# A change to a kernel

A Trainium2 kernel in raw Bass for eight cores. Each change is traced through the code before it is run; then its result is given, and at the end why.

## The inputs

From the reference program:

~~~python
D_MODEL = 1024
BATCH = 2
SEQ = 8192
DEPTH = 1
ATTN_HEADS = 8
HEAD_DIM = 64
ATTN_W = ATTN_HEADS * HEAD_DIM
MOBA_BLOCK = 256
MOBA_TOPK = 3
Q_CHUNK = 64
POOL_GROUPS = 4
POOL_GROUP_W = 128
POOL_W = POOL_GROUPS * POOL_GROUP_W
POOL_WINDOWS = (2, 4, 8, 16)
NUM_BUCKETS = 32
MAX_DISTANCE = 128
D_FF = 2816
CONV_W = 3
EPS = 1e-6
IN_W = 3 * ATTN_W + POOL_W + 2 * D_MODEL
def setup_inputs(seed: int = 0) -> dict:
    key = jax.random.key(seed)
    ks = jax.random.split(key, 20)
    L, D = DEPTH, D_MODEL
    nrm = lambda k, shape, s: jax.random.normal(k, shape, jnp.float32) * s
    return {
        "x": nrm(ks[0], (BATCH, SEQ, D), 1.0),
        "c": nrm(ks[1], (BATCH, D), 1.0),
        "ada_w": nrm(ks[2], (L, D, 6 * D), 0.1 * D ** -0.5),
        "ada_b": nrm(ks[3], (L, 6 * D), 0.02),
        "norm1_g": 1.0 + nrm(ks[4], (L, D), 0.05),
        "w_in": nrm(ks[5], (L, D, IN_W), D ** -0.5),
        "q_norm_g": 1.0 + nrm(ks[6], (L, HEAD_DIM), 0.05),
        "k_norm_g": 1.0 + nrm(ks[7], (L, HEAD_DIM), 0.05),
        "rel_bias": nrm(ks[8], (NUM_BUCKETS, ATTN_HEADS), 0.5),
        "pool_w": nrm(ks[9], (L, POOL_GROUPS, POOL_GROUP_W, POOL_GROUP_W), POOL_GROUP_W ** -0.5),
        "pool_scale": 1.0 + nrm(ks[10], (L, POOL_W), 0.1),
        "w_branch_attn": nrm(ks[11], (L, ATTN_W, D), ATTN_W ** -0.5),
        "w_branch_pool": nrm(ks[12], (L, POOL_W, D), POOL_W ** -0.5),
        "w_out": nrm(ks[13], (L, D, D), D ** -0.5),
        "norm2_g": 1.0 + nrm(ks[14], (L, D), 0.05),
        "w_up": nrm(ks[15], (L, D, 2 * D_FF), D ** -0.5),
        "conv_w": nrm(ks[16], (L, CONV_W, 2 * D_FF), CONV_W ** -0.5),
        "conv_b": nrm(ks[17], (L, 2 * D_FF), 0.02),
        "w_down": nrm(ks[18], (L, D_FF, D), D_FF ** -0.5),
    }
~~~

## The kernel

This version passes the check below. Parts that the changes do not touch are left out, as marked.

~~~python
import numpy as np
import ml_dtypes
from contextlib import ExitStack
import concourse.bass as bass
import concourse.mybir as mybir
from concourse.bass_utils import run_bass_kernel_spmd
F32 = mybir.dt.float32
BF16 = mybir.dt.bfloat16
AF = mybir.ActivationFunctionType
ALU = mybir.AluOpType
AX = mybir.AxisListType
NEG = -30000.0
# ... lines 13 to 17 left out
def build_nc():
    nc = bass.Bass("TRN2", target_bir_lowering=False)
    din = lambda n, s, d=F32: nc.dram_tensor(n, list(s), d, kind="ExternalInput").ap()
# ... lines 21 to 30 left out
    traw_d = din("traw", [128, 8, 388])
    cmask_d = din("cmask", [128, 388])
    rb31_d = din("rb31", [128, 8])
# ... lines 34 to 61 left out
    with st:
        arena = st.enter_context(nc.sbuf_tensor("arena", [128, ARENA_KB * 256], F32))
# ... lines 64 to 153 left out
        TK = Alloc(205, 206)
        kms = [TK([4, n], F32) for n in (28, 4)]
# ... lines 156 to 159 left out
        Tnear = T2([8, 388], F32)
        Vld = T2([64 * 64], BF16)
        T2([252], F32)
        cmask = T2([388], F32)
        rb31 = T2([8], F32)
# ... lines 165 to 185 left out
        h2T = Alloc(145.5, 177.75)([8, 8, 258], BF16)
# ... lines 187 to 237 left out
        NPOS = len(order)
# ... lines 239 to 244 left out
        for pos in range(NPOS):
# ... lines 246 to 254 left out
        gates_after = lambda pos: gate_step[pos] if pos < NPOS else gate_tail[0:2] if pos == NPOS else gate_tail[2:]
        assert len(gate_tail) == 8
        km1_s, kmp_s = sem("kms"), sem("kmp")
        nsq_s, nsum_s, nrs0_s, nrs_s, kn_s = (sem(n) for n in ("norm_sq", "norm_sum", "norm_rs0", "norm_rs", "norm_done"))
        v_s, p_s, sg_s = (sem(n) for n in ("v_done", "p_done", "sg_done"))
        grp, last_grp = {}, {}
# ... lines 261 to 276 left out
        for pos, wt in enumerate(order):
# ... lines 278 to 283 left out
            last_grp[pos] = len(freed) - 1
# ... lines 285 to 289 left out
        for pos in range(NPOS + 2):
            if pos >= 2 and order[pos - 2] < 64:
                ct_no["k", pos - 2] = len(ct_no)
            if 1 <= pos <= NPOS and (own(order[pos - 1]) or order[pos - 1] >= 64):
# ... lines 294 to 305 left out
        mm_s, ctmm_s, ct_s = (sem(n) for n in ("proj_mm", "kq_tr", "kq_copied"))
# ... lines 307 to 320 left out
        tab_in = [sem("%s_in" % n) for n in ("validb", "notown", "tnear", "traw_rest")]
# ... lines 322 to 337 left out
            e.wait_ge(sg_s, sg_no[sl, 8 * half + 6] + 1)
            e.dma_start(out=SGS_v[:, 8 * half:8 * half + 8, sl * 256:(sl + 1) * 256], in_=sgst[:, 8 * half:8 * half + 8]).then_inc(sgs_out[half], 16)
        def sync_proj(e):
            e.dma_start(out=cT, in_=cT_d).then_inc(cT_in, 16)
            for i in range(16):
                half, kt = i // 8, i % 8
                e.dma_start(out=adaw[kt][:, half * 1024:(half + 1) * 1024], in_=adaw_v[kt, :, half * 1024:(half + 1) * 1024]).then_inc((adaw2_in if half else adaw_in)[kt], 16)
                if i == 2:
                    e.dma_start(out=g1c, in_=g1c_d).then_inc(g1c_in, 16)
                    e.dma_start(out=ada1c, in_=ada1c_d).then_inc(ada1c_in, 16)
                    e.dma_start(out=gkcol, in_=gkcol_d).then_inc(gk_in, 16)
                    e.dma_start(out=gqcol, in_=gqcol_d).then_inc(gq_in, 16)
                    e.dma_start(out=hflag, in_=hflag_d).then_inc(hflag_in, 16)
                if i in (8, 14, 15):
                    sync_x(e, (8, 14, 15).index(i))
            for pos in range(3, 7):
                sync_x(e, pos)
            for pos in range(NPOS + 3):
                if pos + 7 < NPOS:
                    sync_x(e, pos + 7)
                if pos == NPOS - 4:
                    for i, (dst, src) in enumerate(((validb, validb_d), (notown, notown_d))):
                        e.dma_start(out=dst, in_=src).then_inc(tab_in[i], 16)
                if pos == 2:
                    e.wait_ge(mod0_s, 16)
                    e.wait_ge(ident_s, 1)
                    e.dma_start(out=Kaug0[64:96], in_=onehot_d).then_inc(k1_in[0], 16)
                if 1 <= pos <= NPOS:
                    wt = order[pos - 1]
                    if wt < 64 and wt == kv_last[wt // 4]:
                        g = wt // 4
                        e.wait_ge(v_s, v_no[pos - 1] + 1)
                        e.dma_start(out=VS_v[:, :, g * 256:(g + 1) * 256], in_=Vst[g % 2]).then_inc(vst_out[g % 2], 16)
                if 2 <= pos <= NPOS + 1:
                    wt = order[pos - 2]
                    if wt < 64 and wt % 8 == 7:
                        sl = wt // 8
                        e.wait_ge(ct_s, ct_no["q", pos - 2] + 1)
                        e.dma_start(out=QS_v[:, :, sl * 256:(sl + 1) * 256], in_=Qst[sl % 2]).then_inc(qst_out[sl % 2], 16)
                    if wt == 65:
                        e.wait_ge(ct_s, ct_no["q", pos - 2] + 1)
                        e.dma_start(out=QS_v[:, :, 2048:2064], in_=Qsth).then_inc(qsth_out, 16)
                if pos >= 3:
                    wt = order[pos - 3]
                    if wt < 64 and wt == kv_last[wt // 4]:
                        g = wt // 4
                        e.wait_ge(ct_s, ct_no["k", pos - 3] + 1)
                        e.dma_start(out=KS_v[:, :, g * 512:(g + 1) * 512], in_=Kst[g % 2]).then_inc(kst_out[g % 2], 16)
                if 1 <= pos <= NPOS:
                    for sl, gt in gate_step[pos - 1]:
                        if sl == 8:
                            e.wait_ge(sg_s, sg_no[8, 0] + 1)
                            e.dma_start(out=SGS_v[:, :, 2048:2064], in_=sgsh).then_inc(sgsh_out, 16)
                        elif gt % 8 == 6:
# ... lines 392 to 401 stand in the diff
            e.wait_ge(qsth_out, 16)
            e.dma_start(out=Qaug0[0:64, 0:QT], in_=QS[0]).then_inc(qa_in[0], 16)
            sync_kmean(e, 0)
            for i in range(2):
                e.wait_ge(kst_out[i], 112)
            e.dma_start(out=Kaug0[0:64, 0:56 * 128], in_=KS[0, :, 0:56 * 128]).then_inc(ka_in[0], 16)
            for i in range(2):
                e.wait_ge(vst_out[i], 112)
            e.wait_ge(hb_s, NPOS)
            e.dma_start(out=Vld[:, 0:56 * 64], in_=VS[0, :, 0:56 * 64]).then_inc(vld_in, 16)
        def sync_kmean(e, i):
            b0, b1 = ((0, 28), (28, 32))[i]
            kmT4 = kmeanT[0:64].rearrange("p (hp two) b -> p hp two b", two=2)
            e.wait_ge(kmp_s, i + 1)
            if i:
                e.wait_ge(gate1_s, 1)
            e.dma_start(out=kmT4[:, :, 0, b0:b1], in_=kmp[i][0:64]).then_inc(kmt_in, 16)
            e.dma_start(out=kmT4[:, :, 1, b0:b1], in_=kmp[i][64:128]).then_inc(kmt_in, 16)
        def tensor_mod(e, half):
            e.wait_ge(mod0_s, 8 * half + 8)
            for ct in range(8 * half, 8 * half + 8):
                mm = e.matmul(bank(5, 1, off=ct), lhsT=aacc0[:, ct * 128:(ct + 1) * 128], rhs=onesm[:, 0:1], start=True, stop=True)
            mm.then_inc(modmm_s, 1)
        def tensor_tr_h(e, pos):
            e.wait_ge(hb_s, pos + 1)
            if pos >= 2:
                e.wait_ge(hT_s, pos - 1)
            for k in range(8):
                tr = e.transpose(bank16(tr_bank(pos))[:, k * 128:(k + 1) * 128], hb[pos % 3][:, k * 128:(k + 1) * 128], ident_bf)
            tr.then_inc(tr_s, 1)
        def tensor_free(e, gi):
            if gi >= 4:
                e.wait_ge(*freed[gi - 4])
        def tensor_gates(e, sl, gt):
            gi = grp["g", (sl, gt)]
            zb = RING[gi % 4]
            tensor_free(e, gi)
            if sl == 8:
                e.wait_ge(hTh_s, 2)
                for g in range(16):
                    for k in range(8):
                        mm = e.matmul(bank(zb, 16, off=g * 16), lhsT=Wg[:, k, g * 128:(g + 1) * 128], rhs=hTh[:, k, :], start=k == 0, stop=k == 7)
            else:
                for u in range(2):
                    for k in range(8):
                        mm = e.matmul(bank(zb, 256, off=u * 256), lhsT=Wg[:, k, (gt + u) * 128:(gt + u + 1) * 128], rhs=hTg[sl % 2][:, k, :],
                                      start=k == 0, stop=k == 7)
            mm.then_inc(mm_s, 1)
        def tensor_proj(e, kind, pos, W, col):
            gi = grp[kind, pos]
            zb = RING[gi % 4]
            hv = hT_of(pos)
            tensor_free(e, gi)
            for k in range(8):
                mm = e.matmul(bank(zb), lhsT=hv[:, k, :], rhs=W[:, k, col:col + 512], start=k == 0, stop=k == 7)
            mm.then_inc(mm_s, 1)
        def tensor_tr_kq(e, kind, pos):
            n = ct_no[kind, pos]
            src = knp[pos % 3] if kind == "k" else qnp[pos % 2]
# ... lines 461 to 463 left out
            if kind == "k":
                for hp in range(4):
                    tr = e.matmul(bank(4 + hp // 2, 129, off=hp % 2 * 129), lhsT=src[:, hp * 128:(hp + 1) * 128], rhs=idones[:, 0:129],
                                  start=True, stop=True)
            else:
                for hp in range(4):
                    tr = e.transpose(bank16(4)[:, hp * 128:(hp + 1) * 128], src[:, hp * 128:(hp + 1) * 128], ident_bf)
            tr.then_inc(ctmm_s, 1)
        def tensor_projections(e):
# ... lines 473 to 476 left out
            for pos in range(NPOS + 2):
                if pos + 1 < NPOS:
                    tensor_tr_h(e, pos + 1)
                if pos < NPOS:
# ... lines 481 to 497 left out
                if pos == NPOS:
# ... lines 499 to 505 left out
                if 1 <= pos <= NPOS and has_q(pos - 1):
# ... lines 507 to 520 left out
        def scalar_nsq(e, kind, pos):
            gi = grp[kind, pos]
            ni = norm_no[kind, pos]
            e.wait_ge(mm_s, gi + 1)
# ... lines 525 to 527 left out
        def scalar_v(e, pos):
# ... lines 529 to 531 left out
            e.wait_ge(mm_s, gi + 1)
# ... lines 533 to 536 left out
        def scalar_p(e, pos):
            wt = order[pos]
            gi = grp["p", pos]
            dst = p_own[:, 2 * (wt // 8) + wt % 8 - 6, :] if wt < 64 else p_halo[:, wt - 64, :]
            e.wait_ge(mm_s, gi + 1)
            e.copy(dst, bank(RING[gi % 4])).then_inc(p_s, 1)
# ... lines 543 to 568 left out
        def scalar_gates(e, sl, gt):
            gi = grp["g", (sl, gt)]
            zb = RING[gi % 4]
            e.wait_ge(mm_s, gi + 1)
# ... lines 573 to 578 left out
        def scalar_projections(e):
# ... lines 580 to 582 left out
            for pos in range(NPOS + 2):
                if pos + 4 < NPOS:
                    scalar_xsq(e, pos + 4)
                if pos < NPOS:
# ... lines 587 to 600 left out
                if 1 <= pos <= NPOS and has_q(pos - 1):
                    scalar_qT(e, pos - 1)
        def scalar_kmean(e, i):
            e.wait_ge(km1_s, i + 1)
            e.activation(out=kmp[i], in_=kms[i], func=AF.Copy, scale=gk256).then_inc(kmp_s, 1)
# ... lines 606 to 641 left out
        def vector_hT(e, pos):
            wt = order[pos]
            e.wait_ge(tr_s, pos + 1)
            if not own(wt):
                if pos >= 2:
                    e.wait_ge(mm_s, last_grp[pos - 2] + 1)
                if pos in (18, 19):
                    e.wait_ge(hTh_s, pos - 17)
            elif wt >= 16:
                e.wait_ge(mm_s, grp["g", (wt // 8 - 2, 14)] + 1)
            dst = hT_of(pos)
            for k in range(8):
                v = e.tensor_scalar(out=dst[:, k, :], in0=bank16(tr_bank(pos))[:, k * 128:(k + 1) * 128], scalar1=G1c[:, k:k + 1], scalar2=mod1c[:, k:k + 1],
# ... lines 655 to 661 left out
        def vector_nmul(e, kind, pos):
# ... lines 663 to 666 left out
            dst = (knp if kind == "k" else qnp)[pos % nb]
# ... lines 668 to 671 left out
            e.tensor_tensor(out=dst.rearrange("p (h d) -> p h d", d=64), in0=bank(RING[gi % 4]).rearrange("p (h d) -> p h d", d=64),
                            in1=sm.unsqueeze(2).to_broadcast([128, 8, 64]), op=ALU.mult).then_inc(kn_s, 1)
        def vector_projections(e):
            vector_hT(e, 0)
            for pos in range(NPOS + 1):
                if pos == order.index(55) + 6:
                    vector_kmean(e, 0)
                gates = any(gate_step[p] for p in (pos - 1, pos) if 0 <= p < NPOS)
                if not gates and pos + 1 < NPOS:
# ... lines 681 to 687 left out
                if gates and pos + 1 < NPOS:
                    vector_hT(e, pos + 1)
                if gates and pos + 3 < NPOS:
                    vector_xscale(e, pos + 3)
                if pos == NPOS:
# ... lines 693 to 705 left out
        def vector_kmean(e, i):
# ... lines 707 to 709 left out
            e.tensor_tensor(out=kms[i], in0=ksv[:, :, :, 0], in1=ksv[:, :, :, 1], op=ALU.add).then_inc(km1_s, 1)
# ... lines 711 to 747 left out
        def gpsimd_projections(e):
            for pos in range(NPOS):
                if pos + 4 < NPOS:
# ... lines 751 to 763 left out
        for s in range(8):
            ok = [g for g in range((first_unit[s] + 2) // 3, 48) if 3 * g + 1 < first_unit[s + 1] - 1]
            near_group.append(0 if s == 0 else next(g for g in ok if place(g) - 1 not in fin_at | {HALO_AT}))
        slot_id = lambda h, s: 9 * h + (s if s < 5 else s + 1)
        items = []
        n_unit = n_bias = 0
        for h in range(8):
            units = []
            for s in range(8):
                far = [n for n in range(4 * s + 2)]
                own_b, at = 4 * s + 3, 3 * near_group[s] - first_unit[s]
                seq = [(n, "far") for n in far[:at]] + [(own_b, "own"), (own_b - 1, "adj")] + [(n, "far") for n in far[at:]]
                units += [(s, n, kind, slot_id(h, s), i == 0, i == len(seq) - 1) for i, (n, kind) in enumerate(seq)]
            groups = [units[i:i + 3] for i in range(0, len(units), 3)]
            groups.insert(HALO_AT, None)
            for p, us in enumerate(groups):
                it = dict(kind="grp" if us else "halo", h=h, p=p, units=us, e=len(items), unit0=n_unit, bias0=n_bias)
                it["sp"] = it["e"] % 2
                n_unit += len(us) if us else 1
                n_bias += sum(u[2] != "far" for u in us) if us else 1
                it.update(unit1=n_unit, bias1=n_bias)
                it["lo"] = 128 if us and us[0][2] == "own" else 0
                items.append(it)
        n_exp = len(items)
        head_end = {h: 49 * h + 49 for h in range(8)}
        GATE_PE = {17: "a", 19: "b", 42: "Ta", 44: "Tb", 46: "Tc"}
        GATE_DVE = {18: (0,), 19: (1,), 24: (2,), 25: (3,), 26: (4,), 27: (5,), 32: (6,), 33: (7,), 34: (8, 9), 35: (10,), 36: (11, 12), 43: (13,), 45: (14,), 46: (15,)}
        ROW_HEADS = (2, 3, 4, 5)
        ADA_PE = {33: 0, 35: 1}
        ADA_DVE = {33: 0, 37: 1}
        out_bank = lambda slot: 6 + slot % 2
        def sync_head(e, h):
            hb_ = h % 2
            if h >= 2:
                e.wait_ge(pv_s, head_end[h - 2])
            e.dma_start(out=Qaug[hb_][0:64, 0:QT], in_=QS[h]).then_inc(qa_in[hb_], 16)
            e.dma_start(out=Kaug[hb_][0:64], in_=KS[h]).then_inc(ka_in[hb_], 16)
            if h >= 1:
                e.wait_ge(vaug_s, 4 * h)
            e.dma_start(out=Vld, in_=VS[h]).then_inc(vld_in, 16)
        def sync_ada(e, h, k):
            i = h - 1
            if k >= 2:
                e.wait_ge(*((ada_s, 8 * i + 1) if k == 2 else (adat_s, 7 * i + k - 2)))
            elif i:
                e.wait_ge(adat_s, 7 * i - 1 + k)
            e.dma_start(out=ada2[k % 2], in_=adaw_v[k, :, ADA[h] * 1024:(ADA[h] + 1) * 1024]).then_inc(ada_in[k % 2], 16)
        def sync_mod_row(e, i):
            e.wait_ge(arow_s, 2 * i + 2)
            e.dma_start(out=MODS[i:i + 1], in_=modrow[0:1]).then_inc(mods_out, 16)
        def sync_mod_cols(e):
            e.wait_ge(mods_out, 64)
            e.dma_start(out=mod2c.rearrange("p (i k) -> p i k", k=8), in_=MODS.rearrange("i (k p) -> p i k", p=128), allow_slow_non_contiguous=True).then_inc(mod2_in, 16)
            e.dma_start(out=ada2c, in_=ada2c_d).then_inc(ada2c_in, 16)
# ... lines 818 to 823 stand in the diff
                e.wait_ge(vst_out[i], 128)
            e.dma_start(out=Vld[:, 56 * 64:64 * 64], in_=VS[0, :, 56 * 64:64 * 64]).then_inc(vlast_in, 16)
            for i in range(2):
                e.wait_ge(kst_out[i], 128)
            e.dma_start(out=Kaug0[0:64, 56 * 128:64 * 128], in_=KS[0, :, 56 * 128:64 * 128]).then_inc(klast_in, 16)
            sync_gates(e, 7, 1)
            e.wait_ge(mm_s, n_grp)
            e.wait_ge(sgs_out[0], 128)
            e.wait_ge(sgs_out[1], 128)
            e.dma_start(out=Kaug1[64:96], in_=onehot_d).then_inc(k1_in[1], 16)
            for it in items:
                h, p = it["h"], it["p"]
                if p == 3 and h < 7:
                    sync_head(e, h + 1)
                if h in ADA and p % 4 == 1 and 5 <= p <= 33:
                    sync_ada(e, h, (p - 5) // 4)
                if p == 2 and 3 <= h <= 6:
                    sync_mod_row(e, h - 3)
                if p == 5 and h == 6:
                    sync_mod_cols(e)
        def gpsimd_vaug(e, h):
            vo = 64 * (h % 2)
            vl3 = Vld.rearrange("p (t d) -> p t d", d=64)
            e.wait_ge(vld_in, 16 * (h + 1))
            if h >= 2:
                e.wait_ge(pv_s, head_end[h - 2])
            for qd in range(4):
                if h == 0 and qd == 3:
                    e.wait_ge(vlast_in, 16)
                e.tensor_copy(Vaug[h % 2][:, qd * 16:(qd + 1) * 16, vo:vo + 64], vl3[:, qd * 16:(qd + 1) * 16, :]).then_inc(vaug_s, 1)
        def gpsimd_const(e, i):
            e.memset(Vaug[i][:, :, 64 - 64 * i:128 - 64 * i], 1.0).then_inc(v1_s, 1)
            e.wait_ge(v1_s, i + 1)
            if i == 1:
                e.memset(Qaug1[0:64, QT:QP], 0.0).then_inc(qz_s, 1)
                e.wait_ge(qz_s, 4)
                e.memset(Qaug1[64:96, :], 0.0).then_inc(qz_s, 1)
                e.wait_ge(qz_s, 5)
        def gpsimd_ada(e, h, k):
            i = h - 1
            e.wait_ge(ada_in[k % 2], 16 * (4 * i + k // 2 + 1))
            if k == 0:
                if i:
                    e.wait_ge(adamm_s, 2 * i)
                e.tensor_scalar(out=aacc, in0=ada2[0], scalar1=cact[:, 0:1], scalar2=None, op0=ALU.mult).then_inc(ada_s, 1)
            else:
                e.wait_ge(ada_s, 8 * i + k)
                e.tensor_scalar(out=adat, in0=ada2[k % 2], scalar1=cact[:, k:k + 1], scalar2=None, op0=ALU.mult).then_inc(adat_s, 1)
                e.wait_ge(adat_s, 7 * i + k)
                e.tensor_tensor(out=aacc, in0=aacc, in1=adat, op=ALU.add).then_inc(ada_s, 1)
        def gpsimd_attention(e):
            e.wait_ge(mm_s, last_grp[NPOS - 1] + 1)
            gpsimd_const(e, 0)
            gpsimd_vaug(e, 0)
            e.wait_ge(ctmm_s, n_ct)
            e.wait_ge(mm_s, n_grp)
# ... lines 880 to 900 left out
        def tensor_gate1_first(e, i):
            t0, t1 = ((0, 14), (14, 17))[i]
            e.wait_ge(kmt_in, 32 * i + 32)
            if i == 0:
                e.wait_ge(hT_s, NPOS)
# ... lines 906 to 915 left out
        def tensor_scores(e, it):
# ... lines 917 to 933 left out
            for i, (s, n, kind, slot, first, last) in enumerate(it["units"]):
# ... lines 935 to 950 left out
        def tensor_pv(e, it):
# ... lines 952 to 963 left out
                tensor_slot_free(e, h, slot)
                for kt in range(62):
                    mm = e.matmul(bank(out_bank(slot), 16), lhsT=Vaug[hb_][:, kt, :], rhs=pf[:, kt * 16:(kt + 1) * 16], start=kt == 0, stop=kt == 61)
                mm.then_inc(pv_s, 1)
                return
            for i, (s, n, kind, slot, first, last) in enumerate(it["units"]):
                if first:
                    tensor_slot_free(e, h, slot)
                for ktl in range(2):
                    if kind == "own":
                        o, q0, nq = (256, 0, 256) if ktl == 0 else (128, 128, 128)
                    else:
                        o, q0, nq = ktl * 256, 0, 256
                    mm = e.matmul(bank(out_bank(slot), nq, off=q0), lhsT=Vaug[hb_][:, 2 * n + ktl, :], rhs=pf[:, 512 * i + o:512 * i + o + nq],
                                  start=first and ktl == 0, stop=last and ktl == 1)
                if last and i < len(it["units"]) - 1:
                    mm.then_inc(pvslot_s, 1)
                if i == len(it["units"]) - 1:
                    mm.then_inc(pv_s, 1)
        def tensor_ada(e, h, c):
            i = h - 2
            zb = out_bank(9 * h + 6)
            if c == 0:
                e.wait_ge(fin_s, 9 * h + 7)
                e.wait_ge(ada_s, 8 * i + 8)
            else:
                e.wait_ge(arow_s, 2 * i + 1)
            e.matmul(bank(zb, parts=1), lhsT=onesm[:, 0:1], rhs=aacc[:, c * 512:(c + 1) * 512], start=True, stop=True).then_inc(adamm_s, 1)
        def tensor_between(e, h, p):
            if h < 7 and p in GATE_PE:
                part = GATE_PE[p]
                if part == "a":
                    e.wait_ge(fin_s, 9 * h + 4)
                elif part == "Ta":
                    e.wait_ge(fin_s, 9 * h + 8)
                if part in ("a", "b"):
                    tensor_gate1(e, h + 1, part, out_bank(9 * h + 5))
                else:
                    tensor_gateT(e, h + 1, part[1], out_bank(9 * h + 7))
            if h in ROW_HEADS and p in ADA_PE:
                tensor_ada(e, h, ADA_PE[p])
        def tensor_attention(e):
            e.wait_ge(ct_s, n_ct)
            for i, zb in enumerate((0, 7, 5)):
                tensor_gateT(e, 0, "abc"[i], zb)
            e.wait_ge(sg_s, n_sg)
            e.wait_ge(p_s, len(p_no))
            behind = []
            for it in items:
                tensor_scores(e, it)
                behind.append(it)
                if len(behind) > 2:
                    tensor_pv(e, behind.pop(0))
                tensor_between(e, it["h"], it["p"])
# ... lines 1018 to 1023 stand in the diff
                e.wait_ge(qk_s, it["unit1"])
                if it["bias1"] > it["bias0"]:
                    e.wait_ge(bias_s, it["bias1"])
                if n_e >= 3:
                    e.wait_ge(pv_s, n_e - 2)
                n = 992 if it["kind"] == "halo" else len(it["units"]) * 512
                e.activation(out=pf[:, lo:n], in_=psum[:, sp * 1536 + lo:sp * 1536 + n], func=AF.Exp).then_inc(ex_s, 1)
        gmb = gm.unsqueeze(2).to_broadcast([128, 17, 32])
        def vector_gate(e, h, op, zb):
            if op in (0, 1):
                e.wait_ge(gate1_s, 2 * h + op + 1)
            elif op < 13:
                e.wait_ge(gv_s, gv_at(h) + op)
            else:
                e.wait_ge(gateT_s, 3 * h + op - 12)
                if h == 1:
                    e.wait_ge(qz_s, 5)
            if op == 0:
                g = e.tensor_tensor(out=gA[:, 0:16], in0=bank(zb).rearrange("p (t n) -> p t n", n=32), in1=validb[:, 0:16], op=ALU.add)
            elif op == 1:
                g = e.tensor_tensor(out=gA[:, 16], in0=bank(zb, 32), in1=validb[:, 16], op=ALU.add)
            elif op in (2, 5, 8):
                g = e.tensor_reduce(out=gm, in_=gA if op == 2 else gB, axis=AX.X, op=ALU.max)
            elif op in (3, 6):
                g = e.tensor_tensor(out=gE, in0=gA if op == 3 else gB, in1=gmb, op=ALU.is_equal)
            elif op in (4, 7):
                g = e.scalar_tensor_tensor(out=gB, in0=gE, scalar=-2e30, in1=gA if op == 4 else gB, op0=ALU.mult, op1=ALU.add)
            elif op == 9:
                g = e.tensor_scalar(out=gm, in0=gm, scalar1=-1e29, scalar2=None, op0=ALU.max)
            elif op == 10:
                g = e.tensor_tensor(out=gE, in0=gA, in1=gmb, op=ALU.is_ge)
            elif op == 11:
                g = e.tensor_scalar(out=gE, in0=gE, scalar1=1.0, scalar2=-NEG, op0=ALU.subtract, op1=ALU.mult)
            elif op == 12:
                e.wait_ge(gateT_s, 3 * h)
                g = e.tensor_tensor(out=Mf[:, :, 64:96], in0=gE, in1=notown, op=ALU.mult)
            else:
                c0, n = ((0, 1024), (1024, 1024), (2048, 128))[op - 13]
                g = e.tensor_copy(Qaug[h % 2][64:96, c0:c0 + n], ps16[64:96, zb * 1024:zb * 1024 + n])
            g.then_inc(gv_s, 1)
        def vector_gate_first(e, i, op):
            t0, t1 = ((0, 14), (14, 17))[i]
            A_, B_, E_, m_ = gA[:, t0:t1], gB[:, t0:t1], gE[:, t0:t1], gm[:, t0:t1]
            mb = m_.unsqueeze(2).to_broadcast([128, t1 - t0, 32])
            if op == 0:
                e.wait_ge(gate1_s, i + 1)
                e.wait_ge(tab_in[0], 16)
                g = e.tensor_tensor(out=A_, in0=bank(7 * i, 32 * (t1 - t0)).rearrange("p (t n) -> p t n", n=32), in1=validb[:, t0:t1], op=ALU.add)
            else:
                e.wait_ge(gv_s, 12 * i + op)
                if op in (1, 4, 7):
                    g = e.tensor_reduce(out=m_, in_=A_ if op == 1 else B_, axis=AX.X, op=ALU.max)
                elif op in (2, 5):
                    g = e.tensor_tensor(out=E_, in0=A_ if op == 2 else B_, in1=mb, op=ALU.is_equal)
# ... lines 1078 to 1085 left out
                else:
                    e.wait_ge(tab_in[1], 16)
# ... lines 1088 to 1094 left out
        def vector_tnear(e, h):
            if h == 0:
                e.wait_ge(tab_in[2], 48)
            elif h == 1:
                e.wait_ge(tab_in[3], 16)
            e.scalar_tensor_tensor(out=Tnear[:, h, :], in0=Tnear[:, h, :], scalar=rb31[:, h:h + 1], in1=cmask, op0=ALU.subtract, op1=ALU.add).then_inc(tn_s, 1)
# ... lines 1101 to 1108 left out
        def vector_fins(e, it, n_pvslot):
# ... lines 1110 to 1113 left out
            for i, (s, n, kind, slot, first, last) in enumerate(it["units"]):
# ... lines 1115 to 1122 left out
        def vector_bias(e, it):
            h, sp = it["h"], it["sp"]
            if it["kind"] == "halo":
                e.wait_ge(qk_s, it["unit1"])
                sf = psum[:, sp * 1536 + 64:sp * 1536 + 64 + 1040].rearrange("p (s r) -> p s r", r=130)[:, :, 0:32].rearrange("p s (k q) -> p s k q", q=16)[:, :, :, 0:2]
                tn = Tnear[:, h, 384:388].rearrange("p (k q) -> p k q", q=2).unsqueeze(1).to_broadcast([128, 8, 2, 2])
                e.tensor_tensor(out=sf, in0=sf, in1=tn, op=ALU.add).then_inc(bias_s, 1)
                return
            for i, (s, n, kind, slot, first, last) in enumerate(it["units"]):
                bk = 3 * sp + i
                if kind == "own":
                    e.wait_ge(qk_s, it["unit0"] + i + 1)
                    e.tensor_tensor(out=bank(bk, 384, off=128), in0=bank(bk, 384, off=128), in1=Tnear[:, h, 0:384], op=ALU.add).then_inc(bias_s, 1)
                elif kind == "adj":
                    e.wait_ge(qk_s, it["unit0"] + i + 1)
                    e.tensor_tensor(out=bank(bk, 128, off=256), in0=bank(bk, 128, off=256), in1=Tnear[:, h, 256:384], op=ALU.add).then_inc(bias_s, 1)
        def vector_mod_row(e, h, c):
            i = h - 2
            e.wait_ge(adamm_s, 2 * i + c + 1)
            if i and c == 0:
                e.wait_ge(mods_out, 16 * i)
            e.tensor_copy(modrow[0:1, c * 512:(c + 1) * 512], bank(out_bank(9 * h + 6), parts=1)).then_inc(arow_s, 1)
        def vector_attention(e):
            for op in range(8):
                vector_gate_first(e, 0, op)
            vector_kmean(e, 1)
            for op in range(8, 12):
                vector_gate_first(e, 0, op)
            for op in range(12):
                vector_gate_first(e, 1, op)
            vector_tnear(e, 0)
            for i in range(3):
                vector_gate_copy(e, i)
            behind, n_pvslot = [], 0
            for it in items:
                h, p = it["h"], it["p"]
                if p == 0:
                    e.wait_ge(tn_s, h + 1)
                vector_bias(e, it)
                behind.append(it)
                if len(behind) > 2:
                    n_pvslot = vector_fins(e, behind.pop(0), n_pvslot)
                if p == 22 and h < 7:
                    vector_tnear(e, h + 1)
                if h < 7:
                    for op in GATE_DVE.get(p, ()):
                        vector_gate(e, h + 1, op, out_bank(9 * h + (5 if op < 2 else 7)))
                if h in ROW_HEADS and p in ADA_DVE:
                    vector_mod_row(e, h, ADA_DVE[p])
            for it in behind:
                n_pvslot = vector_fins(e, it, n_pvslot)
        br_cols = lambda ci: (16 if ci == 4 else 512, ci * 512)
        pool_of = lambda ci: [("pone", ci, g) for g in range(4)] + [("ptwo", ci, g) for g in range(4)]
        b_list = [("branch", ci, mt) for ci in range(4) for mt in range(8)]
        mseq = pool_of(0) + [("phalo", 4, 0)]
        extra = {b: [it] for b, it in enumerate(pool_of(1))}
        for ci in (2, 3):
            for k, it in enumerate(pool_of(ci)):
                extra.setdefault(8 * ci - 6 + k // 2, []).append(it)
        for i in range(8):
            extra.setdefault(12 + i, []).append(("branch", 4, i))
            extra.setdefault(22 + i, []).append(("out", 4, i))
        after = {}
        for ci in range(3):
            after[8 * ci + 8] = [("ssq", ci, 0)]
# ... lines 1188 to 1195 stand in the diff
            mseq += [("out", j // 8, j % 8)] + after.get(j, [])
            if j + 10 < 32:
                mseq += [b_list[j + 10]] + extra.get(j + 10, [])
        br_no, pl_no, h2_no, o_no, o_free, sq_no, x1_no, cst_no, rb_no = {}, {}, {}, {}, [], {}, {}, {}, {}
        for kind, ci, x in mseq + [("ssq", 3, 0), ("rb", 3, 0)] + [("h2", 3, ct) for ct in range(8)]:
            if kind == "branch":
                br_no[ci, x] = len(br_no)
            elif kind in ("pone", "ptwo"):
                pl_no[kind, ci, x] = len(pl_no)
            elif kind == "phalo":
                pl_no["pone", 4, 0] = len(pl_no)
                pl_no["ptwo", 4, 0] = len(pl_no)
            elif kind == "out":
                o_no[kind, ci, x] = len(o_no)
                x1_no[ci, x] = len(x1_no)
                o_free.append(("x1", len(x1_no)))
            elif kind == "ssq":
                o_no[kind, ci, x] = len(o_no)
                cst_no[ci] = len(cst_no)
                o_free.append(("eps", len(cst_no)))
            elif kind == "rb":
                rb_no[ci] = len(rb_no)
            elif kind == "h2":
                h2_no[ci, x] = len(h2_no)
        last_h2 = {0: (0, 7), 1: (1, 7), 2: (2, 7), 4: (4, 0), 3: (3, 7)}
        n_rb = sorted(rb_no, key=lambda c: rb_no[c])
        Wba_in, Wbp_in, poolw_in, Wout_in = (sem(n) for n in ("Wba_in", "Wbp_in", "poolw_in", "Wout_in"))
        ptab_in = sem("ptab_in")
        sgc_in = [sem("sgc_in%d" % i) for i in range(3)]
        xT_in = adaw2_in
        xTh_in = sem("xTh_in")
        x1_out = adaw_in
        plmm_s, plcp_s, brmm_s, brd_s, mg_s = (sem(n) for n in ("pool_mm", "pool_cp", "br_mm", "br_gated", "merged"))
        omm_s, x1_s, sq_s, eps_s, rs_s, hi_s, hl_s, rb_s, h2f_s, h2T_s, mod2_s = (
            sem(n) for n in ("out_mm", "x1", "x1_sq", "x1_eps", "x1_rs", "rs_hi", "rs_hilo", "rs_bcast", "h2_scaled", "h2T", "mod2"))
        o_sem = {"x1": x1_s, "eps": eps_s}
        pl_bank = lambda ci, g: 2 + g if ci == 0 else 1
        o_bank = lambda kind, ci, x: 6 + o_no[kind, ci, x] % 2
        xbuf = lambda ci: xT[2] if ci == 4 else xT[ci % 2]
        def sync_merge_tables(e):
            e.wait_ge(pv_s, head_end[6])
            for i, (dst, src) in enumerate(((Am, amat_d), (AH, ah_d), (AHH, ahh_d), (pscale, pscale_d))):
                e.dma_start(out=dst, in_=src).then_inc(ptab_in, 16)
            e.wait_ge(gv_s, gv_at(8))
            for p in range(4):
                sync_xT(e, 0, p)
        def gpsimd_merge_weights(e):
            e.wait_ge(pv_s, head_end[6])
            e.dma_start(out=Wba, in_=wba_d.rearrange("(h d) c -> d h c", d=128)).then_inc(Wba_in, 16)
            e.dma_start(out=Wbp, in_=wbp_d.rearrange("(g p) c -> p g c", p=128)).then_inc(Wbp_in, 16)
            e.dma_start(out=poolw, in_=poolw_d).then_inc(poolw_in, 16)
            e.dma_start(out=Wout, in_=wout_d.rearrange("(k p) c -> p k c", p=128)).then_inc(Wout_in, 16)
        def sync_sgc(e, ci, mt):
            b = br_no[ci, mt]
# ... lines 1250 to 1260 left out
        def sync_merge(e):
# ... lines 1262 to 1271 left out
            for kind, ci, x in mseq:
# ... lines 1273 to 1277 left out
                elif kind == "h2" and x % 2 == 1 and ci < 2:
# ... lines 1279 to 1301 left out
        def tensor_ssq(e, ci):
            tensor_o_free(e, "ssq", ci, 0)
            e.wait_ge(sq_s, x1_no[ci, 7] + 1)
            zb = o_bank("ssq", ci, 0)
# ... lines 1306 to 1329 left out
        def tensor_merge(e):
# ... lines 1331 to 1334 left out
            for kind, ci, x in mseq:
# ... lines 1336 to 1373 left out
                elif kind == "ssq":
                    tensor_ssq(e, ci)
                elif kind == "rb":
                    tensor_rb(e, ci)
        def scalar_sq(e, ci, ct):
            e.wait_ge(x1_s, x1_no[ci, ct] + 1)
            if ct == 0 and 1 <= ci < 4:
                e.wait_ge(omm_s, o_no["ssq", ci - 1, 0] + 1)
            e.activation(out=(sqT if ci < 4 else sqh)[:, ct, :], in_=xbuf(ci)[:, ct, :], func=AF.Square).then_inc(sq_s, 1)
        def scalar_h2(e, ci, ct):
            n = h2_no[ci, ct]
            e.wait_ge(h2f_s, n + 1)
            e.activation(out=h2T[:, ct, 2 * ci:2 * ci + 2, 2:258], in_=h2f[n % 2].rearrange("p (s t) -> p s t", t=256), func=AF.Identity,
                         bias=mod2c[:, 8 + ct:9 + ct]).then_inc(h2T_s, 1)
        def scalar_merge(e):
            for kind, ci, x in mseq:
                if kind == "pone":
                    e.wait_ge(plmm_s, pl_no["pone", ci, x] + 1)
                    if ci >= 1:
                        e.wait_ge(plmm_s, pl_no["ptwo", ci - 1, x] + 1)
                    if ci == 1 and x == 0:
                        e.wait_ge(plmm_s, pl_no["ptwo", 4, 0] + 1)
                    e.copy(pooledT[x], bank(pl_bank(ci, x))).then_inc(plcp_s, 1)
                elif kind == "ptwo":
                    e.wait_ge(plmm_s, pl_no["ptwo", ci, x] + 1)
                    if ci == 1 and x == 0:
                        e.wait_ge(bias_s, n_bias)
                    if x == 0 and ci >= 2:
                        e.wait_ge(brmm_s, br_no[ci - 2, 7] + 1)
                    e.activation(out=pool2T[ci % 2][:, x, :], in_=bank(pl_bank(ci, x)), func=AF.Copy, scale=pscale[:, x:x + 1]).then_inc(plcp_s, 1)
                elif kind == "phalo":
                    e.wait_ge(plmm_s, pl_no["pone", 4, 0] + 1)
                    e.wait_ge(plmm_s, pl_no["ptwo", 0, 0] + 1)
                    e.copy(pooledT[0][:, 0:64], bank(1, 64)).then_inc(plcp_s, 1)
                    e.wait_ge(plmm_s, pl_no["ptwo", 4, 0] + 1)
                    for g in range(4):
                        a = e.activation(out=pool2Th[:, g, :], in_=bank(1, 16, off=g * 16), func=AF.Copy, scale=pscale[:, g:g + 1])
                    a.then_inc(plcp_s, 1)
                elif kind == "out":
                    scalar_sq(e, ci, x)
                elif kind == "h2" and ci < 4:
                    scalar_h2(e, ci, x)
        def vector_mod2(e):
            e.wait_ge(mod2_in, 16)
            e.wait_ge(ada2c_in, 16)
            e.wait_ge(g2c_in, 16)
            e.tensor_tensor(out=mod2c, in0=mod2c, in1=ada2c, op=ALU.add).then_inc(mod2_s, 1)
            e.wait_ge(mod2_s, 1)
            e.scalar_tensor_tensor(out=G2c, in0=mod2c[:, 16:24], scalar=1.0, in1=g2c, op0=ALU.add, op1=ALU.mult).then_inc(mod2_s, 1)
            e.wait_ge(mod2_s, 2)
        def vector_eps(e, ci):
            n = cst_no[ci]
            p, w = (16, 1) if ci == 4 else (128, 4)
            e.wait_ge(omm_s, o_no["ssq", ci, 0] + 1)
            if n >= 1:
                e.wait_ge(rs_s, n)
            e.tensor_scalar(out=rsm[0:p, 0:w], in0=bank(o_bank("ssq", ci, 0), w, p), scalar1=1.0 / 1024.0, scalar2=EPS, op0=ALU.mult, op1=ALU.add).then_inc(eps_s, 1)
        def vector_hilo(e, ci):
            n = cst_no[ci]
            p, w = (16, 1) if ci == 4 else (128, 4)
            e.wait_ge(rs_s, n + 1)
            if n >= 1:
                e.wait_ge(rb_s, n)
            e.tensor_copy(rhl[0:p, 0:w], rsm[0:p, 8:8 + w]).then_inc(hi_s, 1)
            e.wait_ge(hi_s, n + 1)
            e.tensor_tensor(out=rhl[0:p, 8:8 + w], in0=rsm[0:p, 8:8 + w], in1=rhl[0:p, 0:w], op=ALU.subtract).then_inc(hl_s, 1)
        def vector_h2(e, ci, ct):
            n = h2_no[ci, ct]
            if n >= 2:
                e.wait_ge(h2T_s, n - 1)
            e.wait_ge(rb_s, rb_no[ci] + 1)
            if ci < 4:
                e.scalar_tensor_tensor(out=h2f[n % 2], in0=xT[ci % 2][:, ct, :], scalar=G2c[:, ct:ct + 1], in1=bank(0), op0=ALU.mult, op1=ALU.mult).then_inc(h2f_s, 1)
                return
            hv = h2f[n % 2][:, 0:128].rearrange("p (k t) -> p k t", t=16)
            for k in range(8):
                v = e.scalar_tensor_tensor(out=hv[:, k, :], in0=xTh[:, k, :], scalar=G2c[:, k:k + 1], in1=bank(0, 16), op0=ALU.mult, op1=ALU.mult)
            v.then_inc(h2f_s, 1)
            e.wait_ge(h2f_s, n + 1)
            for k in range(8):
                v = e.scalar_tensor_tensor(out=h2T[:, k, :, 0:2], in0=hv[:, k, :].rearrange("p (s c) -> p s c", c=2), scalar=mod2c[:, 8 + k:9 + k],
                                           in1=hflag.rearrange("p (s c) -> p s c", c=2), op0=ALU.add, op1=ALU.mult)
            v.then_inc(h2T_s, 1)
        def vector_merge(e):
            vector_mod2(e)
            for kind, ci, x in mseq:
                if kind == "branch":
                    b = br_no[ci, x]
                    n = br_cols(ci)[0]
                    e.wait_ge(brmm_s, b + 1)
                    e.wait_ge(sgc_in[b % 3], 32 * (b // 3 + 1))
                    if b >= 2:
                        e.wait_ge(mg_s, b - 1)
                    e.tensor_tensor(out=t1[b % 2][:, 0:n], in0=bank(2 + b % 2, n), in1=sgc[b % 3][:, 0, 0:n], op=ALU.mult).then_inc(brd_s, 1)
                    e.tensor_tensor(out=t2[b % 2][:, 0:n], in0=bank(4 + b % 2, n), in1=sgc[b % 3][:, 1, 0:n], op=ALU.mult).then_inc(brd_s, 1)
                elif kind == "out":
                    n = br_cols(ci)[0]
                    xs_ = xbuf(ci)[:, x, :]
                    e.wait_ge(omm_s, o_no["out", ci, x] + 1)
                    if x % 2 == 0:
                        e.wait_ge(*((xTh_in, 16) if ci == 4 else (xT_in[4 * (ci % 2) + x // 2], 16 * (ci // 2 + 2))))
                    e.scalar_tensor_tensor(out=xs_, in0=bank(o_bank("out", ci, x), n), scalar=mod2c[:, x:x + 1], in1=xs_, op0=ALU.mult, op1=ALU.add).then_inc(x1_s, 1)
                elif kind == "ssq":
                    vector_eps(e, ci)
                elif kind == "rb":
                    vector_hilo(e, ci)
                elif kind == "h2":
                    vector_h2(e, ci, x)
        def gpsimd_rs(e, ci):
            n = cst_no[ci]
            p, w = (16, 1) if ci == 4 else (128, 4)
            e.wait_ge(eps_s, n + 1)
            if n >= 1:
                e.wait_ge(hl_s, n)
            e.tensor_tensor(out=rsm[0:p, 8:8 + w], in0=rsm[0:p, 0:w], in1=negh[0:p, 0:w], op=ALU.pow).then_inc(rs_s, 1)
        def gpsimd_merge(e):
            for kind, ci, x in mseq:
                if kind == "branch":
                    b = br_no[ci, x]
                    n = br_cols(ci)[0]
                    mv = mergedT[ci % 2] if ci < 4 else mergedTh
                    e.wait_ge(brd_s, 2 * b + 2)
                    if x == 0 and 2 <= ci < 4:
                        e.wait_ge(omm_s, o_no["out", ci - 2, 7] + 1)
                    e.tensor_tensor(out=mv[:, x, :], in0=t1[b % 2][:, 0:n], in1=t2[b % 2][:, 0:n], op=ALU.add).then_inc(mg_s, 1)
                elif kind == "ssq":
                    gpsimd_rs(e, ci)
        steps = [(0, w, s) for w in range(2) for s in range(3)] + [(0, 0, 3), (0, 1, 3)]
        steps += [(fp, w, s) for fp in range(1, 22) for w in range(2) for s in range(4)]
        n_steps = len(steps)
        step_pair = [(1, 2, 3)[j % 3] if j < 6 else (j - 6) % 4 for j in range(n_steps)]
        step_before = [max([i for i in range(max(0, j - 6), j) if step_pair[i] == step_pair[j]], default=None) for j in range(n_steps)]
        step_no = {st_: j for j, st_ in enumerate(steps)}
# ... lines 1507 to 1522 left out
        def gpsimd_channel(e):
# ... lines 1524 to 1527 left out
            e.wait_ge(h2T_s, len(h2_no))
# ... lines 1529 to 1568 left out
        def tensor_channel(e):
            e.wait_ge(h2T_s, h2_no[4, 0] + 1)
# ... lines 1571 to 1578 left out
            e.wait_ge(h2T_s, len(h2_no))
# ... lines 1580 to 1693 left out
def kernel(x, c, ada_w, ada_b, norm1_g, w_in, q_norm_g, k_norm_g, rel_bias, pool_w,
# ... lines 1695 to 1713 left out
    cmask = np.where(dd >= 0, 0.0, NEG).astype(np.float32)
    rb31 = np.ascontiguousarray(np.broadcast_to(rel_bias[31][None, :], (128, 8))).astype(np.float32)
# ... lines 1716 to 1723 left out
    for g, w in enumerate(wins):
# ... lines 1725 to 1731 left out
    for g, w in enumerate(wins):
# ... lines 1733 to 1736 left out
    common = {
# ... lines 1738 to 1741 left out
        "traw": traw, "cmask": cmask, "rb31": rb31, "onehot": onehot,
# ... lines 1743 to 1752 left out
    for i in range(4):
        AH[32 * i:32 * i + 32, 4 * i:4 * i + 4, :] = A_prev
        for g, w in enumerate(wins):
# ... lines 1756 to 1764 left out
    for core in range(8):
# ... lines 1766 to 1801 left out
    for core in range(8):
# ... lines 1803 to 1806 left out
~~~

## The check

Each version is built for the chip and then run in the instruction-level simulator with its race detector on. The run must end, and the outputs must be finite and agree with the reference within bounds. A version can fail by a data race, a semaphore race, a deadlock, NaN or inf, wrong values, a read of memory that it has not written, or a refusal by the build. The simulator fills memory that was never written with NaN and refuses most reads of bytes that still belong to an earlier tile.

## Change 1, to the kernel above

~~~diff
--- before.py
+++ after.py
@@ -392,10 +392,6 @@
                             sync_gates(e, sl, gt // 8)
                 if pos == NPOS - 1:
                     sync_first_head(e)
-                if pos == NPOS:
-                    e.wait_ge(mm_s, last_grp[NPOS - 1] + 1)
-                    for i, (dst, src) in enumerate(((Tnear[:, 0], traw_d[:, 0]), (cmask, cmask_d), (rb31, rb31_d))):
-                        e.dma_start(out=dst, in_=src).then_inc(tab_in[2], 16)
         def sync_first_head(e):
             for i in range(2):
                 e.wait_ge(qst_out[i], 64)
@@ -818,6 +814,8 @@
             e.dma_start(out=g2c, in_=g2c_d).then_inc(g2c_in, 16)
         def sync_attention(e):
             sync_kmean(e, 1)
+            for dst, src in ((Tnear[:, 0], traw_d[:, 0]), (cmask, cmask_d), (rb31, rb31_d)):
+                e.dma_start(out=dst, in_=src).then_inc(tab_in[2], 16)
             sync_gates(e, 7, 0)
             e.dma_start(out=Tnear[:, 1:8], in_=traw_d[:, 1:8]).then_inc(tab_in[3], 16)
             for i in range(2):
@@ -1018,6 +1016,7 @@
             for it in behind:
                 tensor_pv(e, it)
         def scalar_attention(e):
+            e.activation(out=kms[1][:, 0, 0:1], in_=kms[1][:, 0, 0:1], func=AF.Exp)
             for it in items:
                 n_e, sp, lo = it["e"], it["sp"], it["lo"]
                 pf = PT[n_e % 3].rearrange("p k q -> p (k q)")
@@ -1188,8 +1187,8 @@
             after[8 * ci + 11] = [("rb", ci, 0)]
             for p in range(4):
                 after[8 * ci + 12 + p] = [("h2", ci, 2 * p), ("h2", ci, 2 * p + 1)]
-        after[25] = [("ssq", 4, 0)]
-        after[31] += [("rb", 4, 0), ("h2", 4, 0)]
+        after[22] = after.get(22, []) + [("ssq", 4, 0)]
+        after[25] = [("rb", 4, 0), ("h2", 4, 0)]
         for b in range(10):
             mseq += [b_list[b]] + extra.get(b, [])
         for j in range(32):
~~~

### Trace

1. Hunks in order.
 - (a) Removes from `sync_proj` the `mm_s` wait and three DMAs (`Tnear[:, 0]`, `cmask`, `rb31`) on `tab_in[2]`.
 - (b) Puts those DMAs after `sync_kmean(e, 1)`.
 - (c) Adds an unsemaphored in-place Exp on `kms[1][:, 0, 0:1]`, a [128, 1] slice.
 - (d) Moves `ssq 4` to j=22, and `rb 4` and `h2 (4,0)` to j=25. This touches `o_no`, `cst_no`, `rb_no`, `h2_no`.

2. Hunks (a) and (b): does anything replace the removed wait? `sync_kmean(e, 1)` waits `kmp_s` 2 and `gate1_s` 1. `gate1_s` comes from `tensor_gate1_first`, which waits `hT_s` NPOS. The Trainium skill's TensorE page says matmuls complete in program order, so if that call follows the last projections the old wait is implied. Its call site is left out.
 Can it deadlock? `vector_tnear(e, 0)` waits `tab_in[2]` 48 = 3 × 16, and it follows `vector_kmean(e, 1)`, which feeds `kmp_s`. No cycle appears.

3. Hunk (c): the bytes are written by `vector_kmean(e, 1)` and read by `scalar_kmean(e, 1)` after `km1_s` 2. That call is not in the printed `scalar_attention`, so it should stand earlier on the Scalar queue; its site is left out. Shape and memory are legal, and no printed line reads the slice afterwards. The sums are over 256 normalised keys, so Exp overflow (above about 88) is unlikely.

4. Hunk (d), order by hand. `out (4,i)` sits in `extra[22+i]`, emitted at j=12..19, so `ssq 4` at j=22 has all its inputs. `after[22]` keeps `h2 (1,4)`, `(1,5)`. Keys from the loop are 8, 11–16, 19–24 and 27–31; 25 is free.
 New ssq order is 0, 1, 4, 2, 3, and rb order is 0, 1, 4, 2, 3.

5. Does the shared `rsm` survive? `eps 4` has n=2 and waits `rs_s` 2. `rs 4` waits `hl_s` 2 (hilo 1, j=19). `eps 2` (j=24) waits `rs_s` 3. `rs 2` waits `hl_s` 3, given by hilo 4 at j=25. Vector's hilo 4 itself waits only for `rs_s` 3 and `rb_s` 2. So columns 8 and up stay intact, and there is no cycle. No gpsimd branch follows j=21, so blocking there stops no branch.

6. `h2` numbering. Before: (0,*) 0–7, (1,*) 8–15, (2,*) 16–23, (4,0) 24, (3,*) 25–32. After: (4,0) is 16, (2,*) are 17–24, (3,*) unchanged.
 Which waits use `h2_no[4, 0]` as a boundary? `tensor_channel` starts with `e.wait_ge(h2T_s, h2_no[4, 0] + 1)`. Formerly 25: chunks 0, 1, 2 and the halo. Now 17: sixteen scalar results of chunks 0 and 1 plus the vector halo.

7. What does PE read behind it? `steps` begins (0,0,0), (0,0,1), (0,0,2), ..., so s=2 comes third, before (0,0,3). `scalar_h2` writes `h2T[:, ct, 2 * ci:2 * ci + 2, 2:258]`; chunk 2 fills slots 4 and 5. The full wait `len(h2_no)` = 33 comes only later in `tensor_channel`. Lines 1571–1578 between the two are left out; by the old value 25, the s=2 work there relied on the first wait.
 `h2 (2,6)` and `(2,7)` are emitted at j=31, after vector's `out (3,7)`. PE finishes its last out matmul before that and can pass `h2T_s` 17 long since satisfied. Nothing printed orders chunk 2's scalar writes before PE's reads of slots 4 and 5. `ssq 3` and `rb 3` are not in `mseq`, so they lie in the channel part.

8. Another place with `h2T_s`, which has two producers. `vector_h2(4,0)`, n=16, waits 15, then vector increments. `vector_h2(2,0)`, n=17, waits 16 before rewriting `h2f[1]`, which scalar reads for n=15. Fifteen scalar increments plus vector's own make 16, so scalar's `h2 (1,7)` may still be reading. Formerly the write behind the like wait, `h2 (3,0)` at 24, came after `rb 3`, which, if placed in `tensor_channel` as step 7 infers, followed PE's wait for 25. That cover is absent at j=28: `rb 2` needs `sq (2,7)`, which scalar issues before `h2 (1,7)`.

9. Bank 0: `n_rb` is sorted by `rb_no`, so predecessors follow the new order; `tensor_rb`'s waits are left out. `o_bank` alternates by `o_no`, which is recomputed.

10. Weighing: the table move and Exp look sound. The lowered boundary lets PE read chunk 2 of `h2T` unordered with ScalarE's writes, and the ambiguous 16 exposes `h2f[1]` too. The latter could instead be named a semaphore race. The expected first report is a data race; a wait in the unseen channel lines is the main way out.

Verdict before the run: it fails with a data race (chance of passing: 12 in 100).

### Result

The version failed with a data race.

~~~text
RaceCondition: Single-core race (core 0)
WRITE(arena) without proper synchronization with prior op READ(arena) which is Activation instruction #930, but this WRITE is only synchronized with Activation instructions through #929.
Prior Instruction I-19987 : ACT Activation out=[dt.bfloat16@arena_set+89462:[[105472, 128], [258, 2], [1, 256]]] in=[dt.float32@arena_set+32000:[[52736, 128], [1, 512]], dt.float32@arena_set+543:[[52736, 128], [1, 1]], 1, 0] func=ActivationFunctionType.Identity  update:S[h2T]++1
Current Instruction I-23094 : DVE TensorScalarPtr out=[dt.float32@arena_set+32000:[[52736, 128], [1, 512]]] in=[dt.float32@arena_set+640:[[52736, 128], [1, 512]], dt.float32@arena_set+608:[[52736, 128], [1, 1]], dt.float32@psum_set:[[4096, 128], [1, 512]]] op0=AluOpType.mult reverse0=False op1=AluOpType.mult reverse1=False apply_transpose=False is_tensor_scalar_addr=False is_scalar_tensor_tensor=True is_tensor_tensor_scan=False negate_second_output=False  update:S[h2_scaled]++1
~~~

## Trying a fix

Step 8 found it: the write I-23094 is `h2 (2,0)`, n=17, behind a wait for 16; the unfinished read #930 (I-19987) is `h2 (1,7)`, n=15. Count 17 needs all sixteen scalar results. Steps 6 and 7's `tensor_channel` boundary needs the later of `h2_no[2, 7]` and `h2_no[4, 0]`.

~~~diff
--- before.py
+++ after.py
@@ -1440,5 +1440,5 @@
             n = h2_no[ci, ct]
             if n >= 2:
-                e.wait_ge(h2T_s, n - 1)
+                e.wait_ge(h2T_s, n if n - 1 == h2_no[4, 0] else n - 1)
             e.wait_ge(rb_s, rb_no[ci] + 1)
             if ci < 4:
@@ -1567,5 +1567,5 @@
             mm.then_inc(umm_s, 1)
         def tensor_channel(e):
-            e.wait_ge(h2T_s, h2_no[4, 0] + 1)
+            e.wait_ge(h2T_s, max(h2_no[2, 7], h2_no[4, 0]) + 1)
             e.wait_ge(brd_s, 2 * len(br_no))
             tensor_step(e, 0)
~~~

Before n=17 only sixteen scalar increments and VectorE's own exist, so 17 proves that `h2 (1,7)` has read `h2f[1]`. PE again waits for 25, which chunks 0 to 2 and the halo supply without the channel part, so no cycle appears. The left-out waits of `tensor_rb` and `sync_merge` may still assume the old order and hide a second fault, which is the main remaining risk. Chance of passing: 86 in 100.

The patched version passed the check.

The pass confirms the new wait for 17 before `h2 (2,0)` for the simulator; the patched version was not run on a chip. That hunk cures the fault. "needs the later" is a guess about left-out lines 1571 to 1578: the message names no PE read, and no run tested that hunk alone. It puts the boundary back at 25, the count it had before the change.

## Why change 1 failed

The deciding rule is the code's own: `n - 1` counts results of two engines as if they came in order of n. VectorE's own increment can stand in for a ScalarE result that is still missing.

Before the change the halo was n = 24, and `h2 (3,0)` had the same weak wait. What likely covered it is `rb 3`, which is left out of `mseq` and, if it stands in the channel part, followed PE's wait for 25. At 25 all 24 ScalarE results issued by then are in.

A chip could be harmed: the Trainium skill's overview says engines run in parallel and meet only through semaphores, so a late ScalarE would read overwritten data. That the timing ever allows it is not run.

The trace in hindsight. Step 8 reached the real pair and the count of 16, but step 10 put another cause first.

Step 7's "the s=2 work there relied on the first wait" and step 10's "lets PE read chunk 2 of `h2T` unordered with ScalarE's writes" are inferences about left-out lines, stated as facts. The message shows neither. The patched version raises that boundary together with the buffer wait, so its pass does not show a second fault there. An order between chunk 2's results and PE's reads may stand in lines not printed.

Steps 2 and 3 rested on unseen call sites; the later pass settles both for the simulator.

To carry over. When the order of steps that signal on a semaphore shared by two engines changes, recount each wait that relies on one of their results. The count proves that result only if it cannot be reached while the result is missing; otherwise something else, such as another wait or an explicit drain, must supply the order.
